# A change to a kernel

A Trainium2 kernel in Tile. Each change is traced through the code before it is run; then its result is given, and at the end why.

## The inputs

From the reference program:

~~~python
D_MODEL = 1024
BATCH = 1
SEQ = 1024
DEPTH = 1
GRID_W = 64
CTX_LEN = 256
EPS = 1e-6
RG_WIDTH = D_MODEL
RG_BLOCKS = 16
RG_BLOCK = RG_WIDTH // RG_BLOCKS
RG_C = 8.0
CONV_W = 4
CONV_PAD_LEFT = 2
ML_WIDTH = D_MODEL
ML_HEADS = 4
ML_HEAD_DIM = ML_WIDTH // ML_HEADS
ML_QKV_BLOCK = 4
ML_CHUNK = 64
N_IN = 2 * RG_WIDTH + 2 * ML_WIDTH + 2 * D_MODEL
D_FF = int(math.ceil(8 * D_MODEL / 3 / 256)) * 256
kernel_name = "hybrid_rglru_mlstm_dit_block"
~~~

The reference program's inputs, by name, type and shape:

~~~text
x: float32 [1, 1024, 1024]
c: float32 [1, 1024]
ctx: float32 [1, 256, 1024]
c_ctx: float32 [1024]
w_mod: float32 [1, 1024, 6144]
b_mod: float32 [1, 6144]
norm1_g: float32 [1, 1024]
norm2_g: float32 [1, 1024]
w_in: float32 [1, 1024, 6144]
rg_conv_w: float32 [1, 4, 1024]
rg_conv_b: float32 [1, 1024]
rg_wa: float32 [1, 2, 16, 64, 64]
rg_ba: float32 [1, 2, 1024]
rg_wx: float32 [1, 2, 16, 64, 64]
rg_bx: float32 [1, 2, 1024]
rg_lambda: float32 [1, 2, 1024]
ml_conv_w: float32 [1, 4, 1024]
ml_conv_b: float32 [1, 1024]
ml_wq: float32 [1, 256, 4, 4]
ml_wk: float32 [1, 256, 4, 4]
ml_wv: float32 [1, 256, 4, 4]
ml_wi: float32 [1, 2, 3072, 4]
ml_bi: float32 [1, 2, 4]
ml_wf: float32 [1, 2, 3072, 4]
ml_bf: float32 [1, 2, 4]
ml_norm_g: float32 [1, 1024]
ml_skip: float32 [1, 1024]
w_branch_rg: float32 [1, 1024, 1024]
w_branch_ml: float32 [1, 1024, 1024]
w_out: float32 [1, 1024, 1024]
w_ffn_in: float32 [1, 1024, 5632]
w_ffn_out: float32 [1, 2816, 1024]
final_norm_g: float32 [1024]
~~~

## The kernel

This version passes the check below. Parts that the changes do not touch are left out, as marked.

~~~python
from contextlib import ExitStack
import concourse.bass as bass
import concourse.tile as tile
from concourse import mybir
from concourse._compat import with_exitstack
F32 = mybir.dt.float32
F32R = mybir.dt.float32r
AF = mybir.ActivationFunctionType
ALU = mybir.AluOpType
PSUM = bass.MemoryType.PSUM
DRAM = bass.MemoryType.DRAM
D = 1024
T = 1024
TC = 256
KT = 8
EPS = 1e-6
NFF = 22
LP = 1284
XL = 1287
LAT = 259
NH = 4
NEG = -1e30
AHEAD = 3
EARLY = 8
KEEP = 4
MPP = 4
ENG4 = {mybir.EngineType.PE, mybir.EngineType.Activation, mybir.EngineType.DVE, mybir.EngineType.Pool}
VEC = {}
# ... lines 29 to 33 left out
NVEC = _o
@with_exitstack
def hybrid_block(ctx, tc, xT, ctxT, vec, gbias, wmod, wmt, win, wbr, wbm, wo, wfi, wfo, qkvt, wif, rgw,
                 ident_d, masks_d, sel_d, gsel_d, outT, dbg=None):
    nc = tc.nc
    def pool(name, bufs=1, space=None):
        kw = {} if space is None else {"space": space}
        if space is not DRAM:
            kw["reuse_waits"] = "tile"
        return tc.tile_pool(name=name, bufs=bufs, **kw)
    cp = ctx.enter_context(pool("const"))
# ... lines 45 to 47 left out
    vt = cp.tile([128, NVEC], F32, name="vt")
    nc.sync.dma_start(vt, vec)
    def V(name, i=0, n=1):
        o = VEC[name][0] + i
        return vt[:, o:o + n]
    ident = cp.tile([128, 128], F32, name="ident")
    sel = cp.tile([128, 2], F32, name="sel")
    ones = cp.tile([128, 128], F32, name="ones")
    nc.gpsimd.memset(ones, 1.0)
    modc = cp.tile([128, 48, 2], F32, name="modc")
    a1 = cp.tile([128, KT, 2], F32, name="a1")
    a2 = cp.tile([128, KT], F32, name="a2")
    g1q = cp.tile([128, KT], F32, name="g1q")
    g2 = cp.tile([128, KT], F32, name="g2")
    s2 = cp.tile([128, KT, 32], F32, name="s2")
    sp = cp.tile([128, 16], F32, name="sp")
    nsp = cp.tile([128, 16], F32, name="nsp")
    skh = cp.tile([128, KT], F32, name="skh")
    s_xm = dp.tile([KT, 128, LP], F32, name="s_xm")
    s_G = dp.tile([128, KT, 128], F32, name="s_G")
    s_v = dp.tile([KT, 128, 10, 128], F32, name="s_v")
    s_y = dp.tile([2, KT, 128, T], F32, name="s_y")
    s_g = dp.tile([2, KT, 128, T], F32, name="s_g")
    s_xs = dp.tile([KT, 128, T], F32, name="s_xs")
    s_h = dp.tile([NFF, 128, T], F32, name="s_h")
    s_e = dp.tile([EARLY, 2, 128, 512], F32, name="s_e")
    s_s = dp.tile([1, T], F32, name="s_s")
    s_row = dp.tile([2, 2, 10, NH, 128], F32, name="s_row")
    def load_split(src, pl=None, tag="w", bufs=2, late=False):
        pl = wp if pl is None else pl
        r = wp.tile([128, KT, 128], F32, tag="wr", name="wr", bufs=3)
        nc.sync.dma_start(r, src)
        h = pl.tile([128, KT, 128], F32R, tag=tag + "h", name="wh", bufs=bufs)
        nc.gpsimd.tensor_scalar(h, r, 1.0, 0.0, op0=ALU.mult, op1=ALU.add)
        l = pl.tile([128, KT, 128], F32R, tag=tag + "l", name="wl", bufs=bufs)
        def low():
            nc.vector.tensor_tensor(l, r, h.bitcast(F32), op=ALU.subtract)
        if late:
# ... lines 86 to 88 left out
    def gemm(w, movs, ks=range(KT), k0=0, k1=KT - 1):
        wh, wl = w[:2]
        for k in ks:
            f, e = k == k0, k == k1
            for o, h, l in movs:
                nc.tensor.matmul(o, lhsT=wh[:, k], rhs=h(k), start=f, stop=False)
            for o, h, l in movs:
                nc.tensor.matmul(o, lhsT=wh[:, k], rhs=l(k), start=False, stop=False)
            for o, h, l in movs:
                nc.tensor.matmul(o, lhsT=wl[:, k], rhs=h(k), start=False, stop=e)
    def at(h, k, sl):
        return h[k][:, sl] if isinstance(h, list) else h[:, k, sl]
    sls = [slice(0, 512), slice(512, 1024)]
    def halves(ps, h, l):
        return [(ps[:, t], (lambda k, t=t: at(h, k, sls[t])), (lambda k, t=t: at(l, k, sls[t]))) for t in range(2)]
    def act_pool():
        return (ap.tile([128, KT, T], F32R, tag="ah", name="ah"), ap.tile([128, KT, T], F32R, tag="al", name="al"))
    def rstd_cols(pool_, v, n, tag):
        P = v.shape[0]
        y = pool_.tile([P, n], F32, tag=tag + "y", name="ry")
        u = pool_.tile([P, n], F32, tag=tag + "u", name="ru")
        nc.scalar.activation(u, v, AF.Sqrt)
        nc.vector.reciprocal(y, u)
        nc.vector.tensor_tensor(u, y, y, op=ALU.mult)
        nc.vector.tensor_tensor(u, u, v, op=ALU.mult)
        nc.vector.tensor_scalar(u, u, -0.5, 1.5, op0=ALU.mult, op1=ALU.add)
        nc.vector.tensor_tensor(y, y, u, op=ALU.mult)
        return y
    def rms_cols(pool_, pc, acc, n):
        for c in range(n):
            nc.tensor.matmul(pc[:, c:c + 1], lhsT=acc[:, c * 128:(c + 1) * 128], rhs=ones[:, 0:1], start=True, stop=True)
        v = pool_.tile([128, n], F32, tag="rmsv", name="rmsv")
        nc.vector.tensor_scalar(v, pc[:, 0:n], 1.0 / D, EPS, op0=ALU.mult, op1=ALU.add)
        return rstd_cols(pool_, v, n, "rms")
    def bcast_col(pool_, y, out):
        dg = pool_.tile([128, 128], F32, tag="dg", name="dg", bufs=4)
        nc.vector.tensor_scalar(dg, ident, y, None, op0=ALU.mult)
        nc.tensor.matmul(out, lhsT=ones, rhs=dg, start=True, stop=True)
    def rms_bcast(pool_, pp, ctag, acc, n, outs):
        y = rms_cols(pool_, pp.tile([128, 512], F32, tag=ctag, name="prms"), acc, n)
        for c in range(n):
            bcast_col(pool_, y[:, c:c + 1], outs(c))
    def log1p_exp_neg(pool_, ab, tag):
        P, n = ab.shape
        d = pool_.tile([P, n], F32, tag=tag + "d", name="lpd")
        l = pool_.tile([P, n], F32, tag=tag + "l", name="lpl")
        z = pool_.tile([P, n], F32, tag=tag + "z", name="lpz")
        nc.scalar.activation(ab, ab, AF.Exp, scale=-1.0)
# ... lines 137 to 146 left out
    def modulate(pool_, x_k, m, a, sh, rb, h, l, tag, n):
        tmp = pool_.tile([128, n], F32, tag=tag, name="mtmp", bufs=2)
        nc.vector.scalar_tensor_tensor(tmp, x_k, a, rb, op0=ALU.mult, op1=ALU.mult)
        nc.scalar.activation(h, tmp, AF.Identity, bias=sh)
        nc.vector.scalar_tensor_tensor(l, tmp, sh, h.bitcast(F32), op0=ALU.add, op1=ALU.subtract)
    def conv(y, X, cw, cb, m):
        nc.vector.tensor_scalar(y, X[:, 0:LP], V(cw, m), V(cb, m), op0=ALU.mult, op1=ALU.add)
        for j in range(1, 4):
            nc.vector.scalar_tensor_tensor(y, X[:, j:j + LP], V(cw, 8 * j + m), y, op0=ALU.mult, op1=ALU.add)
    def conv_pads(X):
        nc.gpsimd.memset(X[:, 0:2], 0.0)
        nc.gpsimd.memset(X[:, 258:261], 0.0)
        nc.gpsimd.memset(X[:, 1285:1287], 0.0)
    uh, ul = act_pool()
    midp = tc.tile_pool(name="mid", bufs=1)
    mid = midp.__enter__()
    cols = mid.tile([128, 3, 128], F32, name="cols")
    decs = mid.tile([128, 128], F32, name="decs")
    ucp = tc.tile_pool(name="uc", bufs=1)
    uc = ucp.__enter__()
    ch = uc.tile([128, KT, TC], F32R, name="ch")
    cl = uc.tile([128, KT, TC], F32R, name="cl")
    wfp = tc.tile_pool(name="wf", bufs=1, side="right", reuse_waits="tile")
    wf_ = wfp.__enter__()
    with pool("p1g", bufs=2, space=PSUM) as pg_, pool("p1s", bufs=3, space=PSUM) as ps_, \
            pool("p1p", bufs=1, space=PSUM) as pc_:
        xpp = tc.tile_pool(name="xp", bufs=3, reuse_waits="tile")
        xp = xpp.__enter__()
        def new_x():
            X = xp.tile([128, XL], F32, tag="X", name="X")
            conv_pads(X)
            return X
        def put_latent(X, pg):
            Xv = X[:, 261:1285].rearrange("p (w r) -> p w r", r=16)
            for t in range(2):
                nc.scalar.activation(Xv[:, :, 8 * t:8 * t + 8], pg[:, t].rearrange("p (r w) -> p w r", r=8), AF.Copy)
        with pool("p0") as p0:
            nc.sync.dma_start(sel, sel_d)
            nc.sync.dma_start(ident, ident_d)
            t = p0.tile([128, 16], F32, name="sil")
# ... lines 187 to 192 left out
            ab = p0.tile([128, 16], F32, name="lamab")
# ... lines 194 to 201 left out
            def load_mod(*idx):
                for i in idx:
                    wms[i] = p0.tile([128, KT, 128], F32, tag="wm", name="wm", bufs=4)
                    nc.sync.dma_start(wms[i], wmod[i])
            def load_x(k):
                x_sb[k] = p0.tile([128, T], F32, tag="x", name="x", bufs=5)
                nc.sync.dma_start(x_sb[k], xT[:, k])
            def load_c():
                for j in range(2):
                    t_ = p0.tile([128, KT, 128], F32, tag="wm", name="wm", bufs=4).rearrange("p (a b) c -> p a (b c)", b=2)
                    nc.sync.dma_start(t_, ctxT[:, 4 * j:4 * j + 4])
                    for k in range(4):
                        c_sb[4 * j + k] = t_[:, k]
            accl, sqx = [p0.tile([128, T], F32, name=n) for n in ("accl", "sqx")]
            accc = p0.tile([128, TC], F32, name="accc")
            rb = p0.tile([128, T], F32, name="rb")
            shw = p0.tile([128, 2], F32, name="shw")
# ... lines 219 to 227 left out
            def mod_a(*idx):
                psb = ps_.tile([128, 512], F32, tag="s", name="psmod")
                for i, ix in enumerate(idx):
                    r = wms[ix]
                    for k in range(KT):
                        q = k % 4
                        nc.tensor.matmul(psb[32 * q:32 * q + 32, 128 * i:128 * i + 128], lhsT=s2[:, k], rhs=r[:, k],
                                         start=k < 4, stop=k >= 4, tile_position=(0, 32 * q))
                mo = p0.tile([128, 512], F32, tag="mo", name="mo", bufs=2)
                nc.scalar.activation(mo[:, 0:128 * len(idx)], psb[:, 0:128 * len(idx)], AF.Copy)
                psms[idx] = mo
            def mod_b(*idx):
                mo, n, i0 = psms[idx], len(idx), idx[0]
                psm = ps_.tile([128, 512], F32, tag="s", name="psm")
                for i in range(n):
                    nc.tensor.matmul(psm[:, 2 * i:2 * i + 2], lhsT=mo[:, 128 * i:128 * i + 128], rhs=sel, start=True, stop=True)
                nc.vector.tensor_tensor(modc[:, i0:i0 + n], psm[:, 0:2 * n].rearrange("p (k c) -> p k c", c=2),
                                        V("b_mod", i0, n).unsqueeze(2).to_broadcast([128, n, 2]), op=ALU.add)
                if i0 >= 8:
                    k = i0 - 8
                    nc.vector.scalar_tensor_tensor(a1[:, k:k + n], modc[:, i0:i0 + n], 1.0,
                                                   V("n1g", k, n).unsqueeze(2).to_broadcast([128, n, 2]), op0=ALU.add, op1=ALU.mult)
            def ctx_sums():
                for k in range(KT):
                    if k == 0:
                        nc.scalar.activation(accc, c_sb[0], AF.Square)
                    else:
                        sq = p0.tile([128, TC], F32, tag="sqc", name="sqc", bufs=2)
                        nc.scalar.activation(sq, c_sb[k], AF.Square)
                        nc.gpsimd.tensor_tensor(accc, accc, sq, op=ALU.add)
            KB = (5, 6, 7, 0, 1, 2, 3, 4)
            def part(k, ms):
                for m in ms:
                    gemm(wfirst[m], halves(pgs[m], uh, ul), [k], *((0, 7) if m < 2 else (KB[0], KB[-1])))
            def un_h(k):
                nc.scalar.activation(uh[:, k], x_sb[k], AF.Copy, scale=a1[:, k, 0:1])
            def un_lo(k):
                nc.vector.scalar_tensor_tensor(ul[:, k], x_sb[k], a1[:, k, 0:1], uh[:, k].bitcast(F32), op0=ALU.mult, op1=ALU.subtract)
            def un_sq(k):
                sq = accl if k == 0 else (rb, sqx)[k % 2]
                nc.scalar.activation(sq, x_sb[k], AF.Square)
                if k:
                    nc.vector.tensor_tensor(accl, accl, sq, op=ALU.add)
            def normed(k):
                nc.vector.scalar_tensor_tensor(x_sb[k], x_sb[k], a1[:, k, 0:1], rb, op0=ALU.mult, op1=ALU.mult)
                nc.scalar.activation(uh[:, k], x_sb[k], AF.Identity, bias=modc[:, k, 0:1])
            def normed_low(k):
                h, l = uh[:, k].bitcast(F32), ul[:, k]
                nc.vector.scalar_tensor_tensor(l, x_sb[k], modc[:, k, 0:1], h, op0=ALU.add, op1=ALU.subtract)
            with tc.manual_schedule(engines=ENG4):
                pgs = [pg_.tile([128, 2, 512], F32, tag="g", name="pg") for _ in range(2)]
# ... lines 279 to 332 left out
                yr = rms_cols(p0, pc_.tile([128, 512], F32, tag="c", name="prms"), accl, 8)
# ... lines 334 to 339 left out
                rbl = [ps_.tile([128, 512], F32, tag="s", name="rbl") for _ in range(2)]
# ... lines 341 to 346 left out
                psh = ps_.tile([128, 512], F32, tag="s", name="psh")
# ... lines 348 to 358 left out
                for m in range(2):
                    pgs.append(pg_.tile([128, 2, 512], F32, tag="g", name="pg"))
                wfirst[3][2]()
                for i, k in enumerate(KB):
# ... lines 363 to 373 left out
                    if i == 3:
                        yc = rms_cols(p0, pc_.tile([128, 512], F32, tag="c", name="prms"), accc, 2)
                    if i == 6:
                        rbc = ps_.tile([128, 512], F32, tag="s", name="rbc")
                        for c in range(2):
                            bcast_col(p0, yc[:, c:c + 1], rbc[:, c * 128:c * 128 + 128])
                    if i in (1, 3):
                        m = (i - 1) // 2
                        X = xs01[m]
                        xv = X[:, 261:1285].rearrange("p (w r) -> p w r", r=16)
                        nc.gpsimd.tensor_tensor(xv, xv, rb.rearrange("p (r w) -> p w r", r=16), op=ALU.mult)
                    if i in (5, 6):
                        m = i - 5
                        X = xs01[m]
# ... lines 388 to 394 left out
        with pool("p1") as p1:
            qvp = tc.tile_pool(name="qv", bufs=1, side="right", reuse_waits="tile")
            qv = qvp.__enter__()
            qk = qv.tile([128, 3, KT, 128], F32, name="qk")
            wi = qv.tile([128, 3, KT, 32], F32, name="wi")
            G = qv.tile([128, KT, 128], F32, name="G")
            wv = p1.tile([128, KT, 128], F32, name="wv")
            M = p1.tile([128, KT, 2, 32], F32, name="M")
            gacc = p1.tile([128, LP], F32, name="gacc")
            gs = p1.tile([128, 16], F32, name="gsel")
            gb = p1.tile([128, 2], F32, name="gb")
# ... lines 406 to 411 left out
            def small_mats():
                nc.vector.tensor_scalar(wi[:, 1], wi[:, 1], 1.0 / 16.0, None, op0=ALU.mult)
                for m in range(KT):
                    ps = ps_.tile([128, 512], F32, tag="s", name="psG")
                    nc.tensor.matmul(ps[:, 0:128], lhsT=qk[:, 0, m], rhs=qk[:, 1, m], start=True, stop=True)
                    nc.tensor.matmul(ps[:, 128:160], lhsT=qk[:, 0, m], rhs=wi[:, 0, m], start=True, stop=False)
                    nc.tensor.matmul(ps[:, 128:160], lhsT=qk[:, 1, m], rhs=wi[:, 1, m], start=False, stop=True)
                    nc.tensor.matmul(ps[:, 160:192], lhsT=qk[:, 2, m], rhs=wi[:, 2, m], start=True, stop=True)
                    nc.vector.tensor_copy(G[:, m], ps[:, 0:128])
                    nc.vector.tensor_scalar(M[:, m, 0], ps[:, 128:160], 0.5, None, op0=ALU.mult)
                    nc.vector.tensor_copy(M[:, m, 1], ps[:, 160:192])
            pcs = []
            def latent(m):
                wfirst.append(load_split(win[16 + m]))
                pgs.append(pg_.tile([128, 2, 512], F32, tag="g", name="pg"))
                gemm(wfirst[m], halves(pgs[-1], uh, ul))
            def context(m):
                pcs.append(pc_.tile([128, 512], F32, tag="c", name="pc"))
                gemm(wfirst[m], [(pcs[-1][:, 0:TC], lambda k: ch[:, k], lambda k: cl[:, k])])
# ... lines 431 to 433 left out
            for m in range(KT):
                if m < 2:
                    X = xs01[m]
                else:
                    X = new_x()
# ... lines 439 to 447 left out
                y = p1.tile([128, LP], F32, tag="cy", name="cy", bufs=1)
                conv(y, X, "mlcw", "mlcb", m)
                xm = p1.tile([128, LP], F32, tag="xm", name="xm", bufs=3)
# ... lines 451 to 453 left out
                vs = p1.tile([128, 10, 128], F32, tag="vs", name="vs", bufs=2)
                for c0 in (0, 4, 8):
                    n = min(4, 10 - c0)
                    pv = ps_.tile([128, 512], F32, tag="s", name="pv")
# ... lines 458 to 465 left out
                else:
                    for a, b in ((0, 512), (512, 1024), (1024, LP)):
                        ps = ps_.tile([128, 512], F32, tag="s", name="pgt")
# ... lines 469 to 476 left out
            def tok(c):
                return c * 128 + (0 if c < 2 else LAT - 256)
            rwp = tc.tile_pool(name="rows", bufs=1, side="right", reuse_waits="tile")
            rw_ = rwp.__enter__()
            def rt(nm, n=128):
                return rw_.tile([128, n], F32, name=nm)
            pgr = ps_.tile([128, 512], F32, tag="s", name="pgr")
            for c in range(10):
                nc.tensor.matmul(pgr[:, 16 * c:16 * c + 16], lhsT=gacc[:, tok(c):tok(c) + 128], rhs=gs, start=True, stop=True)
            gcol = rw_.tile([128, 2, 2, 64], F32, name="gcol")
# ... lines 487 to 490 left out
            pr = ps_.tile([128, 512], F32, tag="s", name="prow")
# ... lines 492 to 507 left out
            pe = ps_.tile([128, 512], F32, tag="s", name="pend")
            er = rw_.tile([1, 4, 128], F32, name="er")
# ... lines 510 to 529 left out
            nc.scalar.activation(ws, LI, AF.Exp, bias=ae)
            nc.scalar.activation(mm, mm, AF.Exp, scale=-1.0)
            nc.scalar.activation(ae, ae, AF.Exp, bias=mp)
            for d in range(2):
                for j, t in enumerate((A, si)):
                    nc.sync.dma_start(s_row[j, d].rearrange("c h t -> (c h) t"), t[64 * d:64 * d + 40])
            dg = rt("dgd")
            nc.vector.tensor_scalar(dg, ident, ae, None, op0=ALU.mult)
            pk = ps_.tile([128, 512], F32, tag="s", name="pcol")
            for j, t in enumerate((LI, ws, mm)):
                nc.tensor.transpose(pk[:, 128 * j:128 * j + 128], t, ident)
            nc.tensor.matmul(pk[:, 384:512], lhsT=ones, rhs=dg, start=True, stop=True)
            nc.vector.tensor_copy(cols, pk[:, 0:384].rearrange("p (a b) -> p a b", a=3))
            nc.vector.tensor_copy(decs, pk[:, 384:512])
            rwp.__exit__(None, None, None)
# ... lines 545 to 547 left out
    def side_gemm(mi):
        w = load_split(win[mi])
        pg = pg_.tile([128, 2, 512], F32, tag="g", name="pg")
        gemm(w, halves(pg, uh, ul))
        return pg
    def side_tanh(pg, t):
        nc.scalar.activation(t, pg.rearrange("p a b -> p (a b)"), AF.Tanh, scale=0.5)
        return t
    def side_store(j, m, pg, t):
        nc.gpsimd.dma_start(s_g[j, m], side_tanh(pg, t))
    sides = [(j, m) for j in range(2) for m in range(KT)]
    with pool("p2") as p2, pool("p2c", bufs=1, space=PSUM) as pc_:
        PW = 1312
        def wide(tag, bufs, dt=F32, n=LP):
            return p2.tile([128, PW], dt, tag=tag, name=tag, bufs=bufs)[:, 0:n]
        def rg_parts(m, w):
            pg = pg_.tile([128, 2, 512], F32, tag="g", name="pg")
            pc = pc_.tile([128, 512], F32, tag="c", name="pc")
            movs = halves(pg, uh, ul) + [(pc[:, 0:TC], lambda k: ch[:, k], lambda k: cl[:, k])]
            got = {}
            def copies():
                X = got["X"] = wide("X", 2, n=XL)
                conv_pads(X)
                nc.scalar.activation(X[:, 2:258], pc[:, 0:TC], AF.Copy)
                nc.scalar.activation(X[:, 261:1285], pg.rearrange("p a b -> p (a b)"), AF.Copy)
            def taps():
                got["xc"] = wide("xc", 1)
                conv(got["xc"], got["X"], "rgcw", "rgcb", m)
            def high():
                got["xh"] = wide("xh", 1, F32R)
                nc.scalar.activation(got["xh"], got["xc"], AF.Identity)
            def low():
                got["xl"] = wide("X", 2, F32R)
                nc.vector.tensor_tensor(got["xl"], got["xc"], got["xh"].bitcast(F32), op=ALU.subtract)
            return [lambda k=k: gemm(w, movs, [k]) for k in range(KT)], copies, taps, high, low, got
        def side_weights():
            j, m = sides[0]
            return load_split(win[32 + 8 * j + m])
        def side_parts(w):
            j, m = sides.pop(0)
            pg = pg_.tile([128, 2, 512], F32, tag="g", name="pg")
            movs = halves(pg, uh, ul)
            return ([lambda k=k: gemm(w, movs, [k]) for k in range(KT)],
                    lambda: side_store(j, m, pg, p2.tile([128, T], F32, tag="gs", name="st", bufs=2)))
        def rg_weights(m):
            rw = wp.tile([128, KT, 128], F32, tag="wr", name="rw", bufs=3)[:, 0:4]
            nc.sync.dma_start(rw, rgw[:, m])
            rh = p2.tile([128, 4, 128], F32R, tag="rh", name="rh", bufs=1)
            rl = p2.tile([128, 4, 128], F32R, tag="rl", name="rl", bufs=1)
            nc.gpsimd.tensor_scalar(rh, rw, 1.0, 0.0, op0=ALU.mult, op1=ALU.add)
            nc.vector.tensor_tensor(rl, rw, rh.bitcast(F32), op=ALU.subtract)
            return rh, rl
        def gate(m, q, got, rhl):
            d, j = q // 2, q % 2
            (rh, rl), xh, xl = rhl, got["xh"], got["xl"]
            pt = pc_.tile([128, 1536], F32, tag="gt", name="pt")
            for a, b in ((0, 512), (512, 1024), (1024, LP)):
                nc.tensor.matmul(pt[:, a:b], lhsT=rh[:, q], rhs=xh[:, a:b], start=True, stop=False)
                nc.tensor.matmul(pt[:, a:b], lhsT=rh[:, q], rhs=xl[:, a:b], start=False, stop=False)
                nc.tensor.matmul(pt[:, a:b], lhsT=rl[:, q], rhs=xh[:, a:b], start=False, stop=True)
            g = wide(f"g{j}", 4)
            nc.scalar.activation(g, pt[:, 0:LP], AF.Sigmoid, bias=V(("ba", "bx")[j], 8 * d + m))
            return g
        def half_tanh(m, d, r):
            t = wide("t", 3)
            nc.scalar.activation(t, r, AF.Tanh, scale=hsp[:, 8 * d + m:8 * d + m + 1])
            return t
        def recur(d, a, t, b):
            e = LAT + T - 1
            nc.vector.tensor_tensor(b, t, b, op=ALU.mult)
            if d == 0:
                c_, l_, i_ = slice(0, 256), slice(LAT, LAT + T), slice(255, 256)
            else:
                c_, l_, i_ = slice(255, None, -1), slice(e, LAT - 1, -1), slice(0, 1)
            nc.vector.tensor_tensor_scan(b[:, c_], a[:, c_], b[:, c_], 0.0, op0=ALU.mult, op1=ALU.add)
            nc.vector.tensor_tensor_scan(b[:, l_], a[:, l_], b[:, l_], b[:, i_], op0=ALU.mult, op1=ALU.add)
        def tail(m, r, t, ii, gs):
            recur(0, r[0], t[0], ii[0])
            recur(1, r[1], t[1], ii[1])
            h0, h1 = ii[0][:, LAT:LAT + T], ii[1][:, LAT:LAT + T]
            nc.vector.tensor_tensor(h0, h0, h1, op=ALU.add)
            nc.vector.scalar_tensor_tensor(gs, gs, 2.0, h0, op0=ALU.mult, op1=ALU.mult)
            nc.gpsimd.dma_start(s_y[0, m], gs)
        hsp = p2.tile([128, 32], F32, name="hsp")[:, 0:16]
        nc.vector.tensor_scalar(hsp, sp, 0.5, None, op0=ALU.mult)
        A, copies, taps, high, low, got = rg_parts(0, load_split(win[0]))
        for f in A:
            f()
        copies()
        taps()
        high()
        low()
        S, store = side_parts(side_weights())
        for f in S:
# ... lines 642 to 645 left out
        before = None
        with tc.manual_schedule(engines=ENG4):
            for m in range(KT):
                more = m < KT - 1
                if more:
                    A, copies, taps, high, low, ngot = rg_parts(m + 1, nw)
                else:
                    A, store = side_parts(nw)
# ... lines 654 to 675 left out
                pg = pg_.tile([128, 2, 512], F32, tag="g", name="pg")
# ... lines 677 to 686 left out
                for d in range(2):
                    nc.scalar.activation(r[d], r[d], AF.Exp, scale=nsp[:, 8 * d + m:8 * d + m + 1])
                    nc.vector.scalar_tensor_tensor(t[d], r[d], 1.0, t[d], op0=ALU.add, op1=ALU.mult)
                if more:
                    high()
                    low()
                    got = ngot
                gs = p2.tile([128, T], F32, tag="gs", name="gs", bufs=2)
# ... lines 695 to 698 left out
    sidep = tc.tile_pool(name="side", bufs=1, side="right", reuse_waits="tile")
    sp_ = sidep.__enter__()
    def gate_out(n):
        for _ in range(n):
            j, m = sides.pop(0)
            side_store(j, m, side_gemm(32 + 8 * j + m), sp_.tile([128, T], F32, tag="t4", name="t4", bufs=3))
    with pool("p3") as p3, pool("p3s", bufs=4, space=PSUM) as ps_:
        masks = p3.tile([128, 2, 128], F32, name="masks")
        G = p3.tile([128, KT, 128], F32, name="G")
        nc.sync.dma_start(masks, masks_d)
        nc.sync.dma_start(G, s_G)
        def head(h, tm):
            xa = []
            for k in range(2):
                xk = p3.tile([128, LP], F32, tag="xa", name="xa", bufs=2)
                nc.sync.dma_start(xk, s_xm[2 * h + k])
                xa.append(xk)
            vv = p3.tile([128, 10, 257], F32, tag="vv", name="vv", bufs=1)
# ... lines 717 to 719 left out
            SW = p3.tile([128, 2, 8, 128], F32, tag="SW", name="SW", bufs=1)
            Sb = p3.tile([128, 2, 8, 128], F32, tag="Sb", name="Sb", bufs=1)
            for d in range(2):
                nc.sync.dma_start(SW[:, d], s_row[0, d:d + 1, 2:10, h].to_broadcast([128, 8, 128]))
                nc.sync.dma_start(Sb[:, d], s_row[1, d:d + 1, 2:10, h].to_broadcast([128, 8, 128]))
            def col(j, c, d):
                o = 64 * d + 4 * c + h
                return cols[:, j, o:o + 1]
            q = p3.tile([128, 2, T], F32, tag="q", name="q", bufs=1)
            for k in range(2):
                pq = pg_.tile([128, 2, 512], F32, tag="g", name="pq")
                for t in range(2):
                    nc.tensor.matmul(pq[:, t], lhsT=G[:, 2 * h + k], rhs=xa[k][:, LAT + 512 * t:LAT + 512 * t + 512],
                                     start=True, stop=True)
                nc.scalar.activation(q[:, k], pq.rearrange("p a b -> p (a b)"), AF.Copy, scale=1.0 / 64.0)
            for c0 in (0, 4):
                pS = ps_.tile([128, 4, 128], F32, tag="s", name="pS")
                for c in range(c0, c0 + 4):
                    for k in range(2):
                        nc.tensor.matmul(pS[:, c - c0], lhsT=xa[k][:, tok(c + 2):tok(c + 2) + 128],
                                         rhs=q[:, k, c * 128:(c + 1) * 128], start=k == 0, stop=k == 1)
                for d in range(2):
                    Wt = SW[:, d, c0:c0 + 4]
                    nc.vector.tensor_tensor(Wt, Wt, masks[:, d:d + 1, :].to_broadcast([128, 4, 128]), op=ALU.add)
                    for c in range(4):
                        nc.scalar.activation(Wt[:, c], Wt[:, c], AF.Exp, bias=col(0, c0 + c + 2, d))
                    nc.vector.tensor_tensor(Wt, Wt, pS, op=ALU.mult)
            hb = p3.tile([128, 8, 256], F32, tag="hb", name="hb", bufs=1)
            mv = p3.tile([128, 8, 2], F32, tag="mv", name="mv", bufs=2)
            C = [None, None]
            kt = p3.tile([128, 10, 256], F32, tag="kt", name="kt", bufs=1)
            def keys(c):
                pT = ps_.tile([128, 512], F32, tag="s", name="pT")
                for k in range(2):
                    nc.tensor.transpose(pT[:, 128 * k:128 * k + 128], xa[k][:, tok(c):tok(c) + 128], ident)
                nc.scalar.activation(kt[:, c], pT[:, 0:256], AF.Copy)
            def wkeys(d, c):
                xw = p3.tile([128, 256], F32, tag="xw", name="xw", bufs=4)
                nc.gpsimd.tensor_scalar(xw, kt[:, c], col(1, c, d), None, op0=ALU.mult)
                return xw
            def wq(d, c):
                qs = p3.tile([128, 2, 128], F32, tag="qs", name="qs", bufs=4)
                nc.gpsimd.tensor_tensor(qs, q[:, :, (c - 2) * 128:(c - 1) * 128],
                                        Sb[:, d:d + 1, c - 2].to_broadcast([128, 2, 128]), op=ALU.mult)
                return qs
            def prep(d, c, last):
                return (wq(d, c) if c >= 2 else None), (None if last else wkeys(d, c))
            def step(d, c, pre):
                qs, xw = pre
                if c >= 2:
                    l = c - 2
                    po = ps_.tile([128, 512], F32, tag="s", name="po")
                    nc.tensor.matmul(po[:, 0:257], lhsT=SW[:, d, l], rhs=vv[:, c], start=True, stop=False)
                    for k in range(2):
                        nc.tensor.matmul(po[:, 0:257], lhsT=qs[:, k], rhs=C[d][:, k], start=False, stop=k == 1)
                if xw is not None:
                    Cn = p3.tile([128, 2, 257], F32, tag=f"C{d}", name="Cn", bufs=2)
                    for k in range(2):
                        pC = ps_.tile([128, 512], F32, tag="s", name="pC")
                        nc.tensor.matmul(pC[:, 0:257], lhsT=xw[:, 128 * k:128 * k + 128], rhs=vv[:, c], start=True, stop=True)
                        if C[d] is None:
                            nc.vector.tensor_copy(Cn[:, k], pC[:, 0:257])
                        else:
                            o = 64 * d + 4 * c + h
                            nc.vector.scalar_tensor_tensor(Cn[:, k], C[d][:, k], decs[:, o:o + 1], pC[:, 0:257],
                                                           op0=ALU.mult, op1=ALU.add)
                    C[d] = Cn
                if c >= 2:
                    r = p3.tile([128, 1], F32, tag="r", name="r", bufs=4)
                    den = p3.tile([128, 1], F32, tag="den", name="den", bufs=4)
                    nc.vector.tensor_copy(den, po[:, 256:257])
                    nc.vector.scalar_tensor_tensor(r, den, -1.0, col(2, c, d), op0=ALU.mult, op1=ALU.max)
                    nc.vector.tensor_tensor(r, r, den, op=ALU.max)
                    nc.vector.reciprocal(r, r)
                    if (d == 0) == (c <= 5):
                        nc.scalar.activation(hb[:, l], po[:, 0:256], AF.Copy, scale=r)
                    else:
                        nc.vector.scalar_tensor_tensor(hb[:, l], po[:, 0:256], r, hb[:, l], op0=ALU.mult, op1=ALU.add)
                        st = p3.tile([128, 6], F32, tag="st", name="st", bufs=2)
                        nc.vector.bn_stats(st, hb[:, l])
                        nc.vector.bn_aggr(mv[:, l], st)
# ... lines 801 to 804 left out
            def ahead(i):
                if i < len(todo):
                    d, c, last = todo[i]
                    if not last and c not in done:
                        done.add(c)
                        keys(c)
                    pre[i] = prep(d, c, last)
# ... lines 812 to 816 left out
            v = p3.tile([128, 8], F32, tag="lnv", name="lnv")
            nc.vector.tensor_scalar(v, mv[:, :, 1], EPS, None, op0=ALU.add)
            rs = rstd_cols(p3, v, 8, "ln")
            for l in range(8):
                nc.vector.tensor_scalar(hb[:, l], hb[:, l], mv[:, l, 0:1], rs[:, l:l + 1], op0=ALU.subtract, op1=ALU.mult)
            for k in range(2):
                m = 2 * h + k
                y = p3.tile([128, T], F32, tag="y", name="y", bufs=1)
                for c0 in (0, 4):
                    pT = ps_.tile([128, 512], F32, tag="s", name="pT2")
                    for c in range(4):
                        nc.tensor.transpose(pT[:, c * 128:(c + 1) * 128], hb[:, c0 + c, 128 * k:128 * k + 128], ident)
                    yc = y[:, c0 * 128:c0 * 128 + 512]
                    nc.scalar.activation(yc, pT, AF.Copy, scale=V("mlg", m))
                    nc.vector.scalar_tensor_tensor(yc, xa[k][:, LAT + c0 * 128:LAT + c0 * 128 + 512], skh[:, m:m + 1], yc,
                                                   op0=ALU.mult, op1=ALU.add)
                t = tm[k]
# ... lines 834 to 837 left out
        for h in range(NH):
            tm = [side_tanh(side_gemm(24 + 2 * h + k), sp_.tile([128, T], F32, tag="t4", name="t4", bufs=3)) for k in range(2)]
# ... lines 840 to 844 left out
    if True:
        def mix_tiles():
            return ([mp_.tile([128, T], F32R, tag=f"yh{k}", name="yh") for k in range(KT)],
                    [mp_.tile([128, T], F32R, tag=f"yl{k}", name="yl") for k in range(KT)])
        def reload(h, l, src):
            nc.sync.dma_start(l.bitcast(F32), src)
            nc.scalar.activation(h, l.bitcast(F32), AF.Identity)
            nc.vector.tensor_tensor(l, l.bitcast(F32), h.bitcast(F32), op=ALU.subtract)
        yh, yl = mix_tiles()
        gate_out(1)
# ... lines 855 to 862 left out
        finp = tc.tile_pool(name="fin", bufs=1, side="right", reuse_waits="tile")
# ... lines 864 to 866 left out
        xs = fin.tile([128, KT, T], F32, name="xs")
# ... lines 868 to 870 left out
        srow = mp_.tile([128, T], F32, name="srow")
        nc.sync.dma_start(srow, s_s.to_broadcast([128, T]))
        def mod_late(n):
            i0 = mods[0]
            for _ in range(n):
                i = mods.pop(0)
                r = wp.tile([128, KT, 128], F32, tag="wr", name="wr", bufs=3).rearrange("p a b -> p (a b)")
                nc.sync.dma_start(r, wmt[i - 16])
                nc.vector.tensor_tensor_reduce(r, r, srow, 1.0, 0.0, op0=ALU.mult, op1=ALU.add, accum_out=modc[:, i, 0:1])
            nc.vector.tensor_tensor(modc[:, i0:i0 + n, 0], modc[:, i0:i0 + n, 0], V("b_mod", i0, n), op=ALU.add)
        mh, ml = None, None
        nw = load_split(wbr[0])
        for pass_ in range(2 * KT):
# ... lines 884 to 886 left out
            pg = pg_.tile([128, 2, 512], F32, tag="g", name="pg")
# ... lines 888 to 894 left out
            else:
# ... lines 896 to 898 left out
                tg = mp_.tile([128, T], F32, tag="tg", name="tg", bufs=1)
# ... lines 900 to 914 left out
        def area(t, o):
            return lambda k: t[:, 2 * o + k // 2, sls[k % 2]]
# ... lines 917 to 919 left out
        def out_proj(m, t, acc):
            sl = sls[t]
            w = load_split(wo[m])
            po = pg_.tile([128, 2, 512], F32, tag="g", name="po")
# ... lines 924 to 928 left out
            else:
                sq = fin.tile([128, 512], F32, tag="sq", name="sq", bufs=1)
                nc.scalar.activation(sq, xs[:, m, sl], AF.Square)
                nc.vector.tensor_tensor(acc, acc, sq, op=ALU.add)
        def scaled(m, t, rb):
            z = xs[:, m, sls[t]]
            nc.vector.scalar_tensor_tensor(z, z, a2[:, m:m + 1], rb, op0=ALU.mult, op1=ALU.mult)
            return z
        def shifted(z, m, h, l):
            sh = modc[:, 24 + m, 0:1]
            nc.scalar.activation(h, z, AF.Identity, bias=sh)
            nc.vector.scalar_tensor_tensor(l, z, sh, h.bitcast(F32), op0=ALU.add, op1=ALU.subtract)
        accs = [fin.tile([128, 512], F32, tag="acc", name="acc", bufs=2) for _ in range(2)]
        for m in range(KT):
            out_proj(m, 0, accs[0])
        for m in range(KT + 2):
            if m < KT:
                out_proj(m, 1, accs[1])
            if m == 0:
                y = rms_cols(fin, pg_.tile([128, 2, 512], F32, tag="g", name="prms")[:, 0], accs[0], 4)
            elif m == 1:
                pr = pg_.tile([128, 2, 512], F32, tag="g", name="pr")[:, 0]
# ... lines 951 to 957 left out
        dsh = fin.tile([128, 4], F32, name="dsh")
# ... lines 959 to 963 left out
    for n in ("T2", "T3", "T4"):
        hl_ = [ts.tile([128, 4, 512], F32R, tag=n + x, name="t" + x) for x in "hl"]
        opB[n] = tuple((lambda k, t_=t_: t_[:, k]) for t_ in hl_)
    pq = ctx.enter_context(pool("ffg", bufs=8, space=PSUM))
    def bank(tag="p", bufs=8):
        return pq.tile([128, 512], F32, tag=tag, name="p" + tag, bufs=bufs)
    def prod(w, B, o=None, more=False):
        (wh, wl), (bh, bl) = w, B
        new = o is None
        if new:
            o = bank()
        n = 4
        for k in range(n):
            nc.tensor.matmul(o, lhsT=wh(k), rhs=bh(k), start=new and k == 0, stop=False, skip_group_check=True)
            nc.tensor.matmul(o, lhsT=wh(k), rhs=bl(k), start=False, stop=False, skip_group_check=True)
            nc.tensor.matmul(o, lhsT=wl(k), rhs=bh(k), start=False, stop=not more and k == n - 1, skip_group_check=True)
        return o
    def half(w, j):
        return tuple((lambda k, x=x: x[:, 4 * j + k]) for x in w)
    def tile_c():
        return cr.tile([128, 512], F32, tag="c", name="c", bufs=12)
    def add(o, v, p):
        nc.vector.tensor_tensor(o, v, p, op=ALU.add)
        return o
    class Quad:
        def __init__(self, src0, src1):
            self.src = src0, src1
            self.r0 = self.raw(src0)
            self.early = False
            h = wp.tile([128, KT, 128], F32R, tag="wh", name="wh", bufs=2)
            nc.scalar.activation(h, self.r0, AF.Identity)
            l = wp.tile([128, KT, 128], F32R, tag="wl", name="wl", bufs=2)
            nc.vector.tensor_tensor(l, self.r0, h.bitcast(F32), op=ALU.subtract)
            self.w0 = h, l
        def raw(self, src):
            r = wp.tile([128, KT, 128], F32, tag="wr", name="wr", bufs=3)
            nc.sync.dma_start(r, src)
            return r
        def combos(self):
# ... lines 1003 to 1005 left out
            def parts(v):
                h = ff.tile([128, 4, 128], F32R, tag="oh", name="oh", bufs=6)
                l = ff.tile([128, 4, 128], F32R, tag="ol", name="ol", bufs=6)
                nc.scalar.activation(h, v, AF.Identity)
                nc.vector.tensor_tensor(l, v, h.bitcast(F32), op=ALU.subtract)
                return tuple((lambda k, x=x: x[:, k]) for x in (h, l))
            def comb(a, b, op):
                v = ff.tile([128, 4, 128], F32, tag="os", name="os", bufs=3)
                nc.vector.tensor_tensor(v, a, b, op=op)
                return v
# ... lines 1016 to 1021 left out
            self.S4 = parts(comb(A12, S2, ALU.subtract))
        def part(self, i, name, o=None, more=False):
            return prod(half(self.w0, i) if isinstance(i, int) else i, opB[name], o, more)
        def copied(self, p):
            t = tile_c()
            nc.scalar.activation(t, p, AF.Copy)
            return t
        def ahead(self, kept):
            p = self.part(0, "B11", more=True)
            self.r1 = self.copied(p)
            self.c11 = self.copied(self.part(1, "B21", p))
            if kept is not None:
                nc.sync.dma_start(kept[0], self.r1)
                nc.sync.dma_start(kept[1], self.c11)
            self.kept = kept
            self.early = True
        def begin(self):
            if self.early:
                if self.kept is not None:
                    self.r1, self.c11 = tile_c(), tile_c()
                    nc.sync.dma_start(self.r1, self.kept[0])
                    nc.sync.dma_start(self.c11, self.kept[1])
                return
            self.chain = self.part(0, "B11", more=True)
            self.r1 = self.copied(self.chain)
            self.c11 = add(tile_c(), self.r1, self.part(1, "B21"))
        def sum(self):
            return add(tile_c(), self.r1, self.chain) if self.early else self.copied(self.chain)
        def middle(self, before):
            self.chain = self.part(self.S2, "T2", None if self.early else self.chain, True)
            self.u1 = self.sum()
            self.b = self.part(self.S1, "T1", more=True)
            if before is not None:
                before()
            self.part(self.S3, "T3", self.chain, True)
            self.c22 = self.sum()
            add(self.c22, self.c22, self.b)
        def last(self):
            self.part(self.A22, "T4", self.chain)
            c21 = add(self.r1, self.r1, self.chain) if self.early else self.chain
            self.part(self.S4, "B22", self.b)
            add(self.u1, self.u1, self.b)
            return self.c11, self.c22, c21, self.u1
    NP = NFF // 2
    crp = pool("cs")
    cr = crp.__enter__()
    def quad(n):
        j, kind = n // 2, n % 2
        return Quad(wfi[j + kind * NFF], wfi[j + NP + kind * NFF])
# ... lines 1071 to 1097 left out
    def gated(j, kind, q, gs):
        out = []
        if kind == 0:
            for i, p in enumerate(q):
                o = tile_c() if i == 2 else p
                nc.scalar.activation(o, p, AF.Silu)
                out.append(o)
            return out
        for i, p in enumerate(q):
            f, t = ((j, 0), (j + NP, 1), (j + NP, 0), (j, 1))[i]
            nc.vector.tensor_tensor(gs[i], gs[i], p, op=ALU.mult)
            nc.gpsimd.dma_start(s_h[f, :, sls[t]], gs[i])
# ... lines 1110 to 1112 left out
    def hidden(f, pl, tag, bufs):
        i = order.index(f) % KT
        if i // 4 not in hhl:
            hhl[i // 4] = ap.tile([128, KT, T], F32R, tag=("ah", "al")[i // 4], name="hh")
        hh, hl = (hhl[i // 4][:, i % 4 + o] for o in (0, 4))
        g = pl.tile([128, KT, 128], F32, tag=tag, name="g", bufs=bufs).rearrange("p a b -> p (a b)")
        nc.sync.dma_start(g, s_h[f])
        nc.scalar.activation(hh, g, AF.Identity)
        nc.vector.tensor_tensor(hl, g, hh.bitcast(F32), op=ALU.subtract)
        return hh, hl
    gs, before = None, None
# ... lines 1124 to 1133 left out
            def before(n=n, q=q):
                nonlocal gs
                gs = gated(n // 2, n % 2, q.last(), gs)
# ... lines 1137 to 1141 left out
    fin = ctx.enter_context(tc.tile_pool(name="res", bufs=1, side="right", reuse_waits="tile"))
    xs = fin.tile([128, KT, T], F32, name="xs")
    with pool("ffo") as fp:
        warm = fp.tile([128, 32], F32, name="warm")
        nc.scalar.activation(warm[:, 0:1], ones[:, 0:1], AF.Sqrt)
        for m in range(KT):
            nc.sync.dma_start(xs[:, m], s_xs[m])
        def out_part(po, m, sl, ws, hs):
            n = len(hs)
            for i in range(n):
                (wh, wl), (hh, hl) = ws[i], hs[i]
                nc.tensor.matmul(po, lhsT=wh[:, m], rhs=hh[:, sl], start=i == 0, stop=False)
                nc.tensor.matmul(po, lhsT=wh[:, m], rhs=hl[:, sl], start=False, stop=False)
                nc.tensor.matmul(po, lhsT=wl[:, m], rhs=hh[:, sl], start=False, stop=i == n - 1)
        def group(fs):
            return [hidden(f, fp, "fg", 3) for f in fs], [load_split(wfo[f], fp, "o", 6) for f in fs]
# ... lines 1158 to 1168 left out
        def last_out(sl, hooks, last=False):
            n = sl.stop - sl.start
            acc = fp.tile([128, 512], F32, tag="acc", name="acc", bufs=3)
            for m in range(KT):
# ... lines 1173 to 1178 left out
                else:
                    sq = fp.tile([128, 512], F32, tag="sq", name="sq", bufs=2)[:, 0:n]
# ... lines 1181 to 1187 left out
        class Norm:
            def __init__(self, sl, acc, last=False):
                self.sl, self.acc, self.last, self.n = sl, acc, last, sl.stop - sl.start
            def cols(self):
                self.y = rms_cols(fp, bank(), self.acc, self.n // 128)
            def out(self):
# ... lines 1194 to 1197 left out
                if not self.last:
                    rs = fp.tile([128, 512], F32, tag="rs", name="rs", bufs=2)
# ... lines 1200 to 1214 left out
    def __init__(self, t):
        self.t = t
    def tile(self, *a, **k):
        return self.t
_INS = ["xT", "ctxT", "vec", "gbias", "wmod", "wmt", "win", "wbr", "wbm", "wo", "wfi", "wfo", "qkvt", "wif", "rgw",
        "ident", "masks", "sel", "gsel"]
def layout(inputs):
    import numpy as np
    f = {k: np.asarray(v) for k, v in inputs.items()}
    def chan(v):
        v = v.reshape(-1, 128)
        return v.T
    def tiles(w):
        K, N = w.shape
        return np.ascontiguousarray(w.reshape(K // 128, 128, N // 128, 128).transpose(2, 1, 0, 3))
    def toks(x):
        return np.ascontiguousarray(x[0].T.reshape(KT, 128, -1).transpose(1, 0, 2))
# ... lines 1232 to 1275 left out
    return {
# ... lines 1277 to 1280 left out
        "wfo": np.ascontiguousarray(f["w_ffn_out"][0].reshape(NFF, 128, KT, 128)),
        "qkvt": qkvt, "wif": wif, "rgw": rgw, "ident": np.eye(128, dtype=np.float32), "masks": masks, "sel": sel,
        "gsel": gsel,
    }
def kernel(**inputs):
    import numpy as _np
    import concourse.bacc as _bacc
    import concourse.tile as _tile
    from concourse import mybir as _mybir
    from concourse.bass_utils import run_bass_kernel_spmd as _run
    nc = _bacc.Bacc("TRN2", target_bir_lowering=False, num_devices=1)
    lay = layout(inputs)
    arrays, args = {}, []
    for name in _INS:
        a = _np.ascontiguousarray(lay[name])
        arrays[f"in_{name}"] = a
        args.append(nc.dram_tensor(f"in_{name}", a.shape, _mybir.dt.from_np(a.dtype), kind="ExternalInput").ap())
    args.append(nc.dram_tensor("out_0", (128, KT, T), F32, kind="ExternalOutput").ap())
# ... lines 1299 to 1304 left out
~~~

## The check

Each version is built for the chip and then run in the instruction-level simulator with its race detector on. The run must end, and the outputs must be finite and agree with the reference within bounds. A version can fail by a data race, a semaphore race, a deadlock, NaN or inf, wrong values, a read of memory that it has not written, or a refusal by the build. The simulator fills memory that was never written with NaN and refuses most reads of bytes that still belong to an earlier tile. Tile gives a tile its slot at its first write; tiles of one tag take their slots in the order in which the code first writes them, while other ready work may be reordered; a deadlock over slots is found when the kernel is built.

## Change 1, to the kernel above

~~~diff
--- before.py
+++ after.py
@@ -602,9 +602,12 @@
             (rh, rl), xh, xl = rhl, got["xh"], got["xl"]
             pt = pc_.tile([128, 1536], F32, tag="gt", name="pt")
             for a, b in ((0, 512), (512, 1024), (1024, LP)):
-                nc.tensor.matmul(pt[:, a:b], lhsT=rh[:, q], rhs=xh[:, a:b], start=True, stop=False)
-                nc.tensor.matmul(pt[:, a:b], lhsT=rh[:, q], rhs=xl[:, a:b], start=False, stop=False)
-                nc.tensor.matmul(pt[:, a:b], lhsT=rl[:, q], rhs=xh[:, a:b], start=False, stop=True)
+                for o in (0, 64):
+                    s_ = slice(o, o + 64)
+                    kw = dict(tile_position=(o, 0))
+                    nc.tensor.matmul(pt[:, a:b], lhsT=rh[s_, q], rhs=xh[s_, a:b], start=True, stop=False, **kw)
+                    nc.tensor.matmul(pt[:, a:b], lhsT=rh[s_, q], rhs=xl[s_, a:b], start=False, stop=False, **kw)
+                    nc.tensor.matmul(pt[:, a:b], lhsT=rl[s_, q], rhs=xh[s_, a:b], start=False, stop=True, **kw)
             g = wide(f"g{j}", 4)
             nc.scalar.activation(g, pt[:, 0:LP], AF.Sigmoid, bias=V(("ba", "bx")[j], 8 * d + m))
             return g
~~~

### Trace

1. The diff has one hunk, in `gate`. The three K=128 matmuls per column range become a loop over `o` in (0, 64). Each pass takes `s_ = slice(o, o + 64)` of `rh`, `rl`, `xh` and `xl`, and passes `tile_position=(o, 0)`. The output stays `pt[:, a:b]`, all 128 partitions. Flags are `start=True` on the first matmul of each `o` and `stop=True` on the third. Pools, tags, tile shapes and the Sigmoid reader are unchanged.

2. Operand shapes. `rh` is `[128, 4, 128]` F32R, so `rh[s_, q]` is `[64, 128]`: K=64, M=128. `xh[s_, a:b]` is `[64, 512]`, or `[64, 260]` for the last range (1024 to 1284). The start partition is 0 or 64, matching row position `o`. The output starts at partition 0, matching column position 0. Shape and position are legal. Matmul is the reader, F32R is as before, and no left-out line is needed for this.

3. Writers of the new reads. `rg_weights` writes `rh` and `rl` over 128 partitions. `high` writes `xh` and `low` writes `xl` over all partitions and LP columns. Both halves are therefore covered, under the same names, by writes traced before the gate in `got`. Nothing unwritten is read.

4. Banks of `pt`. The tile is `[128, 1536]` F32, 6144 bytes per partition, or three banks of 2048 bytes. Range (0,512) is the first bank, (512,1024) the second and (1024,1284) part of the third. Each output stays inside one bank, and space is unchanged.

5. First trip, a=0, b=512. The PE order is three matmuls from rows 0..63 into the first bank, then three from rows 64..127 into the same bank, partitions and columns. Before the change all three used the full array, so no two row tiles existed. Now the third matmul, `lhsT=rl[s_, q]` with o=0, is followed directly by `lhsT=rh[s_, q]` with o=64.

6. Does anything order that pair? No other engine's instruction sits between them, and no semaphore wait is written. Tile gives two TensorE instructions on one bank queue order only, which is enough except across row tiles. The Trainium skill's PSUM page says different row tiles cannot access one bank at the same time and that software must synchronize them. It reports a collision error at four or more fp32 columns per matmul. Here there are 512 or 260 columns. In-order completion does not help, since row-tiled matmuls overlap while streaming. The pair is an unordered write-write conflict on the bank.

7. Middle and last trips. Range (512,1024) repeats the conflict in the second bank and (1024,1284) repeats it in the third. Moving from one range to the next changes bank, so the o=64 to o=0 step there is harmless. `gate` runs for each q and m, so the conflict recurs throughout and does not hang on the scheduler: the PE program order in the loop puts the two tiles next to each other.

8. Would the values be right if the pair were serialized? With o=0, `start=True` overwrites and the next two accumulate, leaving the sum over rows 0..63. With o=64, `start=True` clears the written bits of the bank over all four quadrants and overwrites all 128 output partitions. The final `pt` holds the rows 64..127 sum only.

9. Could the discarded half be zero? `RG_BLOCK` is 64, so a 128-channel tile probably holds two diagonal blocks; the packing is in left-out lines of `layout`. If block diagonal, output partitions 0..63 depend on rows 0..63 alone and end as zero plus bias. If dense, every output loses half its sum. Either way the lost contribution is not zero, and the Sigmoid gates of those channels are wrong. They feed `recur` and then `s_y`, so the output is finite but wrong.

10. Other possibilities. The first group is closed by `stop=True` before the second starts, so no group is left open. Sigmoid output is bounded, so NaN does not arise. The Activation read of `pt` comes after all writers of the tile, with the ordinary cross-engine wait. The slot turn of tag "gt" is unchanged, so no new slot cycle appears.

11. Weighing. There are two faults, both present on every schedule: two row tiles writing one bank with only queue order between them, and the second `start=True` discarding the first half. The bank conflict occurs while the gate matmuls run, under the race detector, before any output is compared. The wrong sums would show only at the comparison. Whether the detector models row tiles within TensorE is the remaining doubt; if it does not, the failure becomes wrong values. The forecast is a failure, most likely reported first as a data race on the PSUM bank of `pt`.

Verdict before the run: it fails with a data race (chance of passing: 2 in 100).

### Result

The version failed with a data race.

~~~text
PsumBankConflict: PSUM bank conflict (core 0): PE WRITE(pt_1966) and the earlier PE WRITE(pt_1966) both use PSUM bank 5, partitions 0-31, and nothing orders them: the earlier instruction is PE instruction #1076 and engine PE is only synchronized with PE instructions through #1055. PSUM collision: two Tensor Engine matmuls from different row tiles (stationary operands at SBUF partitions 0 and 64, tiling mode 64x128) write the same PSUM bank quadrant (partitions 0-127 and 0-127) without ordering. The PE array runs different row tiles of one tiling mode concurrently; on trn2 this is NRT error 1004 (PSUM_COLLISION) at 4 or more fp32 columns per matmul and silently wrong sums at 1-2 columns.
Prior Instruction I-1969 :  PE Matmult out=[dt.float32@pt_1966_set:[[1536, 128], [1, 512]]] in=[dt.float32r@xh_1870_set:[[1312, 64], [1, 512]], dt.float32r@rl_1935_set:[[512, 64], [1, 128]]] start_tensor_calc=False stop_tensor_calc=True tile_size=(64, 128) tile_position=(0, 0) 
Current Instruction I-1970 :  PE Matmult out=[dt.float32@pt_1966_set:[[1536, 128], [1, 512]]] in=[dt.float32r@xh_1870_set+83968:[[1312, 64], [1, 512]], dt.float32r@rh_1934_set+32768:[[512, 64], [1, 128]]] start_tensor_calc=True stop_tensor_calc=False tile_size=(64, 128) tile_position=(64, 0) 
~~~

## Trying a fix

Steps 5, 6 and 8 found this. Instructions I-1969 (`rl`, `tile_position=(0, 0)`) and I-1970 (`rh`, `tile_position=(64, 0)`) both write `pt_1966`, bank 5, partitions 0-127. Giving each row tile only its own 64 output partitions cures both faults, likely matching the 64-wide `RG_BLOCK` blocks.

~~~diff
--- before.py
+++ after.py
@@ -605,8 +605,8 @@
                 for o in (0, 64):
                     s_ = slice(o, o + 64)
-                    kw = dict(tile_position=(o, 0))
-                    nc.tensor.matmul(pt[:, a:b], lhsT=rh[s_, q], rhs=xh[s_, a:b], start=True, stop=False, **kw)
-                    nc.tensor.matmul(pt[:, a:b], lhsT=rh[s_, q], rhs=xl[s_, a:b], start=False, stop=False, **kw)
-                    nc.tensor.matmul(pt[:, a:b], lhsT=rl[s_, q], rhs=xh[s_, a:b], start=False, stop=True, **kw)
+                    kw = dict(tile_position=(o, o))
+                    nc.tensor.matmul(pt[s_, a:b], lhsT=rh[s_, q, s_], rhs=xh[s_, a:b], start=True, stop=False, **kw)
+                    nc.tensor.matmul(pt[s_, a:b], lhsT=rh[s_, q, s_], rhs=xl[s_, a:b], start=False, stop=False, **kw)
+                    nc.tensor.matmul(pt[s_, a:b], lhsT=rl[s_, q, s_], rhs=xh[s_, a:b], start=False, stop=True, **kw)
             g = wide(f"g{j}", 4)
             nc.scalar.activation(g, pt[:, 0:LP], AF.Sigmoid, bias=V(("ba", "bx")[j], 8 * d + m))
~~~

The two row tiles now write quadrants 0-1 and 2-3 of each bank, so neither the collision nor the clearing by `start=True` reaches the other half. Values hold if `rgw` is packed as two diagonal 64-wide blocks, which is likely but rests on left-out lines. The main new risk is a refusal of a column position of 64 for F32R operands; the column tiles in `mod_a` use F32. The space total is unchanged. Chance of passing: 66 in 100.

The patched version was refused by the build.

~~~text
DOES NOT COMPILE: (Matmult: I-1970)Source Kernel "kernel:"File "kernel.py",line 608 [INTERNAL_ERROR] [NCC_IXCG864] ISA check failed
 6# 0x000055E6B936959B in bin/walrus_driver
[cut]
~~~

### A second try, on top of the first

The bank conflict no longer appears, but the first patch fell short: the build's ISA check refuses I-1970 at line 608. The text is cut and names no field. Line 608 is the first matmul in the `o` loop. Each pass emits three, and in the first message I-1969 closed o=0, so I-1970 likely opens o=64, the first matmul at `tile_position=(64, 64)`. Its operands `rh` and `xh` are F32R. The Trainium skill's PSUM page says float32r matmuls force the full column-group mask, which a tile in the upper 64 columns cannot match; that is the likely refusal. `mod_a` builds with column positions up to 96 on F32 operands. The repair tried here keeps the disjoint output halves, so it reads the same four tiles as F32 through `bitcast`, in the line that unpacks them.

~~~diff
--- before.py
+++ after.py
@@ -600,5 +600,5 @@
         def gate(m, q, got, rhl):
             d, j = q // 2, q % 2
-            (rh, rl), xh, xl = rhl, got["xh"], got["xl"]
+            rh, rl, xh, xl = [x.bitcast(F32) for x in (*rhl, got["xh"], got["xl"])]
             pt = pc_.tile([128, 1536], F32, tag="gt", name="pt")
             for a, b in ((0, 512), (512, 1024), (1024, LP)):
~~~

Both operands of all six matmuls per range become F32, whose column tiles the build already accepts in `mod_a`. The bytes are unchanged, so the three products still sum to the same gates within rounding. Output halves stay in disjoint quadrants, so the collision stays closed. Remaining risks are a row position of 64 combined with column 64 for F32, and the diagonal packing of `rgw`, which the refused build could not test. Chance of passing: 82 in 100.

The patched version passed the check.

The pass confirms that F32 operands build at `tile_position=(64, 64)` and that the off-diagonal blocks of `rh` and `rl` are not needed, a guess at left-out lines until then. It does not prove the mask explanation of the refusal, also a guess. The patch cures the fault and keeps the K=64 row tiles, but gives up F32R in the gate matmuls. The patched version was not run on a chip. `mod_a` needs no mending: its row position stays 0.

## Why change 1 failed

The Trainium skill's PSUM page gives the deciding rule: matmuls of different row tiles of one tiling mode may not write one bank and quadrant at once, and software must order them. PE queue order does not do that, because row tiles run concurrently. Before the change the full 128-row operands left no pair of row tiles. A chip would be harmed too: at 512 or 260 columns the skill gives PSUM_COLLISION, error 1004.

The trace in hindsight. The forecast was right, and steps 5 and 6 decided it. Step 9 guessed at packing in left-out lines of `layout`. The patched version passed while using only the two diagonal 64-wide blocks, which bears out its block-diagonal case. Step 7's claim that `gate` runs for each q and m rested on left-out calls.

The result settles step 11's doubt: the checker does model row tiles. Step 8's second fault follows from the code and the `first_mm` rule but was not run to a comparison. The patched version does not have it, since the `start=True` at `o=64` reaches only the upper two quadrants.

The checker accepts two row tiles in different quadrants of one bank. The vendor's guide, quoted on the skill's PSUM page, words its rule for the whole bank, while the collision measured there was within one quadrant.

To carry over. When a matmul is split by contraction rows into tiles at different `tile_position` rows, check whether two row tiles write one quadrant of one PSUM bank with only PE queue order between them. Check also whether the second tile's `start=True` discards the first tile's sum.
